# A change to a kernel

A Trainium2 kernel in Tile. Each change is traced through the code before it is run; then its result is given, and at the end why.

## The inputs

From the reference program:

~~~python
D_MODEL = 1024
BATCH = 1
SEQ = 256
DEPTH = 4
N_MIXERS = 3
N_HEADS = 16
HEAD_DIM = 64
ATTN_SCALE = HEAD_DIM ** -0.5
BLOCK = 128
NUM_BUCKETS = 32
MAX_DISTANCE = 2048
RMS_EPS = 1e-6
NEG_INF = -1e30
FORCE_SCORE = 1e9
DIL_CONFIGS = ((128, 1), (512, 4), (2048, 16))
N_DIL = len(DIL_CONFIGS)
A_IN = N_DIL * 3 * N_HEADS * HEAD_DIM
B_KV_HEADS = 2
B_WINDOW = 128
B_IN = (N_HEADS + 2 * B_KV_HEADS) * HEAD_DIM
C_KV_HEADS = 2
CMP_BLOCK = 32
CMP_STRIDE = 16
SEL_BLOCK = 64
N_SELECT = 16
C_WINDOW = 512
CMP_HIDDEN = 256
C_IN = N_HEADS * HEAD_DIM + 6 * C_KV_HEADS * HEAD_DIM + 3 * N_HEADS
D_FF = 2816
CONV_WIDTH = 3
N_A = (DEPTH + 2) // 3
N_B = (DEPTH + 1) // 3
N_C = DEPTH // 3
kernel_name = 'hybrid_dilated_sink_nsa_trunk'
_drawn_inputs = setup_inputs
def setup_inputs(seed: int = 0) -> dict:
    key = jax.random.key(seed)
    ks = jax.random.split(key, 17)
    HQ = N_HEADS * HEAD_DIM
    def nrm(k, shape, scale):
        return jax.random.normal(k, shape, jnp.float32) * scale
    return {
        'x': nrm(ks[0], (BATCH, SEQ, D_MODEL), 1.0),
        'rel_table': nrm(ks[1], (NUM_BUCKETS, N_HEADS), 0.3),
        'norm_gains': 1.0 + nrm(ks[2], (DEPTH, 4, D_MODEL), 0.05),
        'a_w_in': nrm(ks[3], (N_A, D_MODEL, A_IN), D_MODEL ** -0.5),
        'a_w_o': nrm(ks[4], (N_A, HQ, D_MODEL), HQ ** -0.5),
        'b_w_in': nrm(ks[5], (N_B, D_MODEL, B_IN), D_MODEL ** -0.5),
        'b_sinks': nrm(ks[6], (N_B, N_HEADS), 0.5),
        'b_w_o': nrm(ks[7], (N_B, HQ, D_MODEL), HQ ** -0.5),
        'c_w_in': nrm(ks[8], (N_C, D_MODEL, C_IN), D_MODEL ** -0.5),
        'c_cmp_pos': nrm(ks[9], (N_C, 2, CMP_BLOCK, HEAD_DIM), 0.1),
        'c_cmp_w1': nrm(ks[10], (N_C, 2, CMP_BLOCK * HEAD_DIM, CMP_HIDDEN), (CMP_BLOCK * HEAD_DIM) ** -0.5),
        'c_cmp_w2': nrm(ks[11], (N_C, 2, CMP_HIDDEN, HEAD_DIM), CMP_HIDDEN ** -0.5),
        'c_w_o': nrm(ks[12], (N_C, HQ, D_MODEL), HQ ** -0.5),
        'ffn_w_up': nrm(ks[13], (DEPTH, D_MODEL, 2 * D_FF), D_MODEL ** -0.5),
        'ffn_conv_w': nrm(ks[14], (DEPTH, CONV_WIDTH, 2 * D_FF), 0.5),
        'ffn_conv_b': nrm(ks[15], (DEPTH, 2 * D_FF), 0.01),
        'ffn_w_down': nrm(ks[16], (DEPTH, D_FF, D_MODEL), D_FF ** -0.5),
    }
def setup_inputs(seed=0):
    import zlib
    import numpy as np
    out = dict(_drawn_inputs(seed))
    spreads = {}
    factors = {'ffn_conv_b': 3.01}
    for name, (base, spread) in spreads.items():
        noise = np.random.default_rng([zlib.crc32(name.encode()), seed]).standard_normal(out[name].shape)
        drawn = base * np.exp(spread * noise) if base else spread * noise
        out[name] = __import__('jax').numpy.asarray(drawn.astype(out[name].dtype))
    for name, factor in factors.items():
        out[name] = (out[name] * factor).astype(out[name].dtype)
    return out
~~~

## The kernel

This version passes the check below. Parts that the changes do not touch are left out, as marked.

~~~python
import math
from contextlib import ExitStack
import numpy as np
import concourse.bass as bass
import concourse.tile as tile
from concourse import mybir
from concourse.masks import make_identity
F32 = mybir.dt.float32
F32R = mybir.dt.float32r
BF16 = mybir.dt.bfloat16
AF = mybir.ActivationFunctionType
ALU = mybir.AluOpType
AX = mybir.AxisListType
PSUM = bass.MemoryType.PSUM
DRAM = bass.MemoryType.DRAM
P = 128
D = 1024
KB = D // P
S = 256
H = 16
HD = 64
NPAIR = H // 2
DEPTH = 4
N_MIXERS = 3
D_FF = 2816
NFF = D_FF // P
NUM_BUCKETS = 32
MAX_DISTANCE = 2048
EPS = 1e-6
BIG = 1e30
DILATIONS = ((128, 1), (512, 4), (2048, 16))
ROW_B, ROW_C, NROW = 1024, 1408, 1792
SCALE = 0.125
UNIT = 1024
U = 1
EVERY = 1
HOLD = 8
AHEAD = 8
ACT_LAG = 3
RAW = 4
ROWS = [slice(0, 64), slice(64, P)]
TILES = [slice(0, P), slice(P, S)]
TURNS = [slice(0, S, 2), slice(1, S, 2)]
WBUFS = 6
TUNED = {'DUPM': 'pool', 'EVC2': '0', 'EVC3': '0', 'CS': 'gg', 'CM': '13', 'BM': '13', 'FREE': '0', 'EVB1': '0', 'EVB4': '0', 'EVC1': '0', 'EVC4': '0', 'EVF': '0', 'BS': 'gv', 'AS': 'vv', 'AEV': '3', 'TAIL': '2', 'CH1': '1', 'CR4': '0', 'CR6': '0', 'BR4': '0', 'BR6': '1', 'XF': '5', 'XA': '3', 'XB': '3', 'XC': '2', 'PFH': '1', 'WARM': '0', 'RG': 'V', 'ORD': '1', 'E1': '3', 'G1': '1', 'X1': '1', 'GATE': 'G', 'CH0': '0', 'CW0': '9', 'CW1': '9', 'PB': '6', 'PTB': '4', 'VHB': '0', 'VHC': '0', 'BPO': '4', 'CPO': '4', 'BLAG': '1', 'CLAG': '1', 'FDB': 'v', 'FDC': 'v', 'FD': 'v', 'FDL': 'v', 'QB': '5', 'VB': '3', 'PA': '8', 'BA': '2', 'AO': '0', 'AQ': '3', 'AV': '0'}
XF = int(TUNED.get("XF", "3"))
XA = int(TUNED.get("XA", "3"))
XB = int(TUNED.get("XB", "3"))
XC = int(TUNED.get("XC", "2"))
def EV(x):
    return int(TUNED.get("EV" + x, "0" if x == "F" else "1"))
BB = int(TUNED.get("BB", "4"))
FREE = int(TUNED.get("FREE", "1"))
TAIL = int(TUNED.get("TAIL", "2"))
ORD = int(TUNED.get("ORD", "1"))
GATE = TUNED.get("GATE", "D")
PB = int(TUNED.get("PB", "8"))
PTB = int(TUNED.get("PTB", "2"))
VB = int(TUNED.get("VB", "3"))
QBUFS = int(TUNED.get("QB", "6"))
def opt(name, default):
    return TUNED.get(name, default)
MIXER = [i % N_MIXERS for i in range(DEPTH)]
def unit_cols(w, cols):
    return w[:, cols].reshape(KB, P, -1).transpose(1, 0, 2).reshape(P, -1)
def tok_units(w):
    n = w.shape[1]
    k = UNIT // n
    blocks = w.reshape(KB, P, n).transpose(1, 0, 2)
    return [blocks[:, i : i + k].reshape(P, -1) for i in range(0, KB, k)]
def a_units(w_in, w_o):
    HQ = H * HD
    out = []
    def qk(hp):
        for g in range(3):
            for i in range(2):
                c0 = (g * 3 + i) * HQ + hp * P
                out.append(unit_cols(w_in, slice(c0, c0 + P)))
    def v(hp, groups):
        for g in groups:
            c0 = (g * 3 + 2) * HQ + hp * P
            both = w_in[:, c0 : c0 + 2 * P].reshape(KB, P, 2 * P).transpose(1, 0, 2)
            for half in range(2):
                out.append(both[:, 4 * half : 4 * half + 4].reshape(P, -1))
    for hp in (0, 2, 4):
        v(hp, (0,))
    for hp in range(NPAIR):
        qk(hp)
        if hp in (0, 2, 4):
            v(hp, (1, 2))
    v(NPAIR - 2, range(3))
    out += [w_o[k * P : (k + 1) * P] for k in range(KB)]
    return out
def pair_cols(r):
    return np.concatenate([np.arange(r * HD, (r + 1) * HD), np.arange((8 + r) * HD, (9 + r) * HD)])
def b_units(w_in, w_o):
    HQ = H * HD
    out = tok_units(w_in[:, np.concatenate([pair_cols(r) for r in range(4)])])
    out += tok_units(w_in[:, HQ : HQ + 2 * P])
    out += [unit_cols(w_in, pair_cols(r)) for r in range(4, NPAIR)]
    out += [w_o[pair_cols(r)] for r in range(NPAIR)]
    return out
def c_units(w_in, w1, w_o):
    HQ = H * HD
# ... lines 105 to 111 left out
    for i in range(2):
        blocks = w1[i].reshape(16, P, 256)
        for c in range(4):
            out.append(blocks[4 * c : 4 * c + 4].transpose(1, 0, 2).reshape(P, -1))
    out += [unit_cols(w_in, pair_cols(r)) for r in range(4, NPAIR)]
    out += [w_o[pair_cols(r)] for r in range(NPAIR)]
    return out
def ff_units(w_up, w_down):
    out = tok_units(np.concatenate([w_up[:, c : c + P] for c in (0, D_FF, P, D_FF + P)], 1))
    out += tok_units(np.concatenate([w_up[:, c : c + P] for c in (2 * P, D_FF + 2 * P)], 1))
    for i in range(3, NFF):
        out.append(unit_cols(w_up, slice(i * P, (i + 1) * P)))
        out.append(unit_cols(w_up, slice(D_FF + i * P, D_FF + (i + 1) * P)))
    out += [w_down[k * P : (k + 1) * P] for k in range(NFF)]
    return out
def pack_weights(t, layers):
    units = []
    for i in layers:
        j = i // N_MIXERS
        if MIXER[i] == 0:
            units += a_units(t["a_w_in"][j], t["a_w_o"][j])
        elif MIXER[i] == 1:
            units += b_units(t["b_w_in"][j], t["b_w_o"][j])
        else:
            units += c_units(t["c_w_in"][j], t["c_cmp_w1"][j], t["c_w_o"][j])
        units += ff_units(t["ffn_w_up"][i], t["ffn_w_down"][i])
    if len(units) % U:
        units.append(np.zeros_like(units[0]))
    n = len(units) // U
    packed = np.empty((n, P, U, UNIT), np.float32)
    for k, u in enumerate(units):
        packed[k // U, :, k % U] = u
    return packed.reshape(n, P, U * UNIT)
def pack_conv(conv_w, conv_b):
    both = np.concatenate([conv_w, conv_b[:, None]], 1)
    return both.reshape(DEPTH, 4, 2, NFF, P).transpose(0, 4, 3, 2, 1).reshape(DEPTH, P, NFF * 8)
def t5_bucket(d):
    max_exact = NUM_BUCKETS // 2
    df = np.maximum(d, 1).astype(np.float32)
    large = max_exact + (
        np.log(df / np.float32(max_exact)) / np.float32(math.log(MAX_DISTANCE / max_exact)) * np.float32(NUM_BUCKETS - max_exact)
    ).astype(np.int32)
    large = np.minimum(large, NUM_BUCKETS - 1)
    return np.where(d < max_exact, d, large)
# ... lines 156 to 175 left out
    slot = (np.arange(P)[:, None] // 16 == np.arange(8)[None]).astype(np.float32)
    return onehot, np.concatenate([mask_c, any_c, slot], 1).copy()
def halves(first, end):
    cut = max(first, end - 2)
    return [(k, h) for k in range(first, cut) for h in range(2)] + [(k, h) for h in range(2) for k in range(cut, end)]
class Trunk:
    def __init__(self, ctx, tc, ins, out, layers):
        self.tc, self.nc, self.ctx, self.ins, self.out, self.layers = tc, tc.nc, ctx, ins, out, layers
        nc = self.nc
        def pool(name, bufs=1, space=None):
            kw = {} if space is None else {"space": space}
            return ctx.enter_context(tc.tile_pool(name=name, bufs=bufs, **kw))
        self.const = pool("const")
        self.work = pool("work")
        self.small = pool("small", 6)
        self.wpool = pool("weights")
        self.dram = pool("scratch", 1, DRAM)
        self.psum = pool("psum", 1, PSUM)
        self.unit = 0
        self.behind = []
        self.marks = []
        self.defer = None
        self.pre = []
        self.bounds = {}
        self.att_layer = None
        self.pool_every = 0
        self.vhi = 0
    def ps_mm(self, name):
        return self.psum.tile([P, 512], F32, tag="mm", bufs=2, name=name)
    def ps_one(self, name):
        return self.psum2.tile([P, 512], F32, tag="one", bufs=2, name=name)
    def ps_big(self, name):
        return self.psum2.tile([P, 2, 512], F32, tag="big", bufs=1, name=name)
    def ps_tr(self, name):
        return self.psum.tile([P, 512], F32, tag="tr", bufs=2, name=name)
    def ps_ot(self, name):
        return self.psum.tile([P, 512], F32, tag="ot", bufs=2, name=name)
    def ps_y(self, t, name):
        if t == 1 and self.two_banks:
            y = self.ps_big(f"y1_{name}")
            return [y[:, i] for i in range(2)]
        return [(self.ps_mm, self.ps_one)[t](f"y{t}_{i}_{name}") for i in range(2)]
    def split(self, hi, lo, src, engine=None, vh=False):
        if vh:
            self.nc.vector.tensor_copy(hi, src)
        else:
            self.nc.scalar.activation(hi, src, AF.Copy)
        return (engine or self.nc.vector).tensor_tensor(lo, src, hi.bitcast(F32), op=ALU.subtract)
    def load(self, c):
        raw = self.wpool.tile([P, U * UNIT], F32, tag="raw", bufs=RAW, name=f"raw{c}")
        self.nc.sync.dma_start(raw, self.ins["weights"][c])
        return raw
    def next_unit(self, pool=None):
        if self.pre:
            return self.pre.pop(0)
        nc = self.nc
        u = self.unit
        if u in self.at_unit:
            self.at_unit.pop(u)()
        self.unit += 1
        c, j = divmod(u, U)
        self.behind = [x for x in self.behind if u < x[0] + x[2]]
        self.bounds[u] = [ins for first, others, _ in self.behind if u >= first for ins in others]
        with ExitStack() as ctx:
            for ins in self.bounds.pop(u - RAW, ()):
                if self.defer is None:
                    ctx.enter_context(self.tc.issue_after(ins))
            if j == 0:
                self.raw = self.ahead.pop(0) if self.ahead else self.load(c)
        pool, bufs = pool or (self.wpool, WBUFS)
        hi = pool.tile([P, UNIT], F32R, tag="wh", bufs=bufs, name=f"wh{u}")
        lo = pool.tile([P, UNIT], F32R, tag="wl", bufs=bufs, name=f"wl{u}")
        with ExitStack() as ctx:
            for ins in self.bounds[u]:
                if self.defer is None:
                    ctx.enter_context(self.tc.issue_after(ins))
            gp = self.pool_every and u % self.pool_every == 0
            vh = self.vhi and u % self.vhi == 0
            raw = self.raw[:, j * UNIT : (j + 1) * UNIT]
            if self.defer is not None:
                nc.scalar.activation(hi, raw, AF.Copy)
                self.defer.append(lambda: nc.vector.tensor_tensor(lo, raw, hi.bitcast(F32), op=ALU.subtract))
            else:
                self.split(hi, lo, raw, nc.gpsimd if gp else None, vh)
        return hi, lo
    def mm3(self, out, lhs, rhs, start, stop):
        lh, ll = lhs
        rh, rl = rhs
        mm = self.nc.tensor.matmul
        mm(out, lh, rh, start=start, stop=False)
        mm(out, lh, rl, start=False, stop=False)
        return mm(out, ll, rh, start=False, stop=stop)
    def setup(self):
        nc, ins = self.nc, self.ins
        self.h = [self.const.tile([P, D], F32, name=f"h{t}") for t in range(2)]
# ... lines 271 to 283 left out
        self.ident = self.const.tile([P, P], F32, name="ident")
        make_identity(nc, self.ident)
        self.neg_half = self.const.tile([P, 1], F32, name="neg_half")
        nc.gpsimd.memset(self.neg_half, -0.5)
        return gain
    def bias_setup(self):
# ... lines 290 to 292 left out
        self.rows = self.dram.tile([H, NROW], F32, name="rows")
        with self.tc.tile_pool(name="setup", bufs=1) as sp:
            onehot = sp.tile([64, NROW], F32, name="onehot")
            nc.sync.dma_start(onehot, ins["onehot"])
            table = sp.tile([64, 32], F32, name="table")
            nc.gpsimd.memset(table, 1.0)
            nc.sync.dma_start(table[:NUM_BUCKETS, :H], ins["rel_table"])
            rows = sp.tile([H, NROW], F32, name="rows_sb")
# ... lines 301 to 306 left out
    def toeplitz(self, dst, head, first, *dims):
        base = self.rows[0:1, 0:1]
        dims = dims or ([1, P], [1, dst.shape[-1]])
        src = bass.AP(base.tensor, base.offset + head * NROW + first, [list(x) for x in dims])
        self.nc.sync.dma_start(dst, src)
    def rstd(self, ms, name):
        nc = self.nc
        v = self.small.tile([P, 1], F32, tag="v", name=f"v_{name}")
        nc.vector.tensor_scalar(v, ms[:, 0:1], ms[:, 1:2], EPS, op0=ALU.add, op1=ALU.add)
        r = self.small.tile([P, 1], F32, tag="r", name=f"r_{name}")
        self.p_last = nc.gpsimd.tensor_tensor(r, v, self.neg_half, op=ALU.pow)
        return r
    def gain(self, layer, n, place, queue=None):
        pool, tag, bufs = place
        g = pool.tile([P, D], F32, tag=tag, bufs=bufs, name=f"gain{layer}_{n}")
        row = self.ins["norm_gains"][layer, n : n + 1]
        (queue or self.nc.gpsimd).dma_start(g, bass.AP(row.tensor, row.offset, [[0, P], [1, D]]))
        return g
    def square(self, ms, i, x, name):
        junk = self.work.tile([P, 512], BF16, tag="junk", bufs=1, name=f"junk_{name}_{i}")
        return self.nc.scalar.activation(junk, x, AF.Square, scale=D**-0.5, accum_out=ms[:, i : i + 1])
    def post_norm(self, t, y, g, name):
        nc = self.nc
        ms = self.small.tile([P, 2], F32, tag="ms", name=f"ms_{name}")
        z = self.work.tile([P, 2, 512], F32, tag="z", bufs=2, name=f"z_{name}")
        def gained(i):
            nc.vector.tensor_tensor(z[:, i], y[i], g[:, i * 512 : (i + 1) * 512], op=ALU.mult)
# ... lines 334 to 341 left out
    def pre_norm(self, t, g, name):
        nc = self.nc
        ms = self.small.tile([P, 2], F32, tag="ms", name=f"ms_{name}")
        for i in range(2):
            square = self.square(ms, i, self.h[t][:, i * 512 : (i + 1) * 512], name)
        z = self.work.tile([P, D], F32, tag="z", bufs=2, name=f"z_{name}")
        r = self.rstd(ms, name)
        for i in range(2):
            sl = slice(i * 512, (i + 1) * 512)
            last = nc.vector.scalar_tensor_tensor(z[:, sl], in0=self.h[t][:, sl], scalar=r, in1=g[:, sl], op0=ALU.mult, op1=ALU.mult)
        self.last = (square, last)
        return z
# ... lines 354 to 367 left out
    def new_yT(self, name):
        return [self.work.tile([P, KB, S], F32R, tag=f"yT{i}", bufs=1, name=f"yT{i}_{name}") for i in range(2)]
    def proj(self, out, yT, unit):
        hi, lo = (u.rearrange("p (k n) -> p k n", k=KB) for u in unit)
        for k in range(KB):
            last = self.mm3(out, (hi[:, k], lo[:, k]), (yT[0][:, k], yT[1][:, k]), k == 0, k == KB - 1)
        return last
    def proj_tok(self, toks, out, yT, units, nk=4):
        for u, unit in enumerate(units):
            hi, lo = (w.rearrange("p (k n) -> p k n", k=nk) for w in unit)
            for k in range(nk):
                kb = u * nk + k
                x = [y[:, kb, toks] for y in yT]
                last = self.mm3(out, x, (hi[:, k], lo[:, k]), kb == 0, kb == len(units) * nk - 1)
        return last
    def early(self, yT, outs, late, more):
        nc = self.nc
        units = [self.next_unit() for _ in range(6)]
        both = [self.ps_ot(f"early{self.unit}_{t}") for t in range(2)]
        for t in range(2):
            if t == 1:
                late()
            self.proj_tok(TILES[t], both[t], yT, units[:4], 2)
            tok = self.work.tile([P, 512], F32, tag="z", bufs=2, name=f"tok{self.unit}_{t}")
            nc.scalar.activation(tok, both[t], AF.Copy)
            last = self.proj_tok(TILES[t], more[:, t * S : (t + 1) * S], yT, units[4:])
            with self.tc.issue_after(last.ins):
                for n in range(4):
                    nc.tensor.transpose(outs[n][:, t * P : (t + 1) * P], tok[:, n * P : (n + 1) * P], self.ident)
    def turn(self, more, n, after):
        nc = self.nc
        tok = self.work.tile([P, 512], F32, tag="z", bufs=2, name=f"tok{self.unit}")
        tok = tok[:, : 2 * n * P].rearrange("p (t n) -> p t n", t=2)
        nc.scalar.activation(tok, more.rearrange("p (t n) -> p t n", t=2)[:, :, : n * P], AF.Copy)
        out = self.ps_tr(f"turn{self.unit}")
        with ExitStack() as ctx:
# ... lines 404 to 409 left out
    def rows_mm(self, y, xT, unit, half, start, stop):
        sl = slice(half * 512, half * 512 + 512)
        return self.mm3(y[half], xT, (unit[0][:, sl], unit[1][:, sl]), start, stop)
    @staticmethod
    def backwards(x):
        ap = [list(a) for a in x.ap]
        return bass.AP(x.tensor, x.offset + ap[-1][1] - 1, ap[:-1] + [[-1, ap[-1][1]]])
    def stats(self, n, name):
        return [self.small.tile([P, n], F32, tag=f"{w}{n}", bufs=6, name=f"{w}_{name}") for w in ("nm", "den")]
    def exps(self, p, s, bias, st, c, floor=BIG, n=None):
        nc = self.nc
        nm, den = (x[:, c : c + 1] for x in st)
        nc.vector.tensor_tensor_reduce(p if n is None else p[:, :n], s, self.backwards(bias), -SCALE, floor, ALU.add, ALU.min, nm)
        self.marks.append(nc.scalar.activation(p, p, AF.Exp, bias=nm, scale=-1.0, accum_out=den))
    def later(self, mark, n=1):
        self.behind.append((self.unit, [mark.ins], n))
    def scale(self, p, rden, c, more=None, how="v"):
        if how == "a":
            assert more is None
            self.nc.scalar.activation(p, p, AF.Copy, scale=rden[:, c : c + 1])
            return
        eng = self.nc.gpsimd if how == "g" else self.nc.vector
        if more is None:
            eng.tensor_scalar(p, p, rden[:, c : c + 1], None, op0=ALU.mult)
        else:
            eng.tensor_scalar(p, p, rden[:, c : c + 1], more, op0=ALU.mult, op1=ALU.mult)
    def p_transposed(self, parts, name):
        nc = self.nc
        ps = self.ps_tr(f"pT_{name}")
        for i, x in enumerate(parts):
            nc.tensor.transpose(ps[:, i * P : (i + 1) * P], x, self.ident)
        n = len(parts) * P
        pt = self.att.tile([P, 2, self.pt_cols], F32R, tag="pt", bufs=self.pt_bufs, name=f"pt_{name}")
        self.split(pt[:, 0, :n], pt[:, 1, :n], ps[:, :n])
        return pt
    def pv(self, out, v, parts, name, start, stop):
        mm = self.nc.tensor.matmul
        if not self.padded:
            pt = self.p_transposed(parts, name)
            mm(out, v[0], pt[:, :, :S], start=start, stop=False)
            mm(out[:, :, P:], v[1], pt[:, :, S:], start=False, stop=stop)
            return
        pt = self.padded_t(parts, name)
        for kt in range(2):
            sl = slice(0, S) if kt else slice(S, 2 * S)
            for i in range(2):
                mm(out[:, 0], v[kt], pt[i][:, sl], start=start and kt == 0 and i == 0, stop=stop and kt == 1 and i == 1)
    def padded_t(self, parts, name):
        ps = self.ps_tr(f"pT_{name}")
        for i, x in enumerate((parts[2], parts[0], parts[1])):
            self.nc.tensor.transpose(ps[:, i * P : (i + 1) * P], x, self.ident)
        pt = self.pts[self.n_pt % len(self.pts)]
        self.n_pt += 1
        self.split(pt[0][:, P:], pt[1][:, P:], ps[:, : 3 * P])
        return pt
    def fold(self, o, a, ps, name, how):
        nc = self.nc
        me, other = ROWS[a], ROWS[1 - a]
        if self.padded:
            tmp = self.att.tile([P, S], F32, tag="tmp", bufs=2, name=f"tmp_{name}")
# ... lines 470 to 475 left out
        tmp = self.att.tile([P, 2, S], F32, tag="tmp", bufs=int(opt("TB", "1")), name=f"tmp_{name}")
# ... lines 477 to 483 left out
    def att_begin(self, L):
# ... lines 485 to 491 left out
        self.att = self.att_ctx.enter_context(self.tc.tile_pool(name="att", bufs=1))
        self.oT = [self.att.tile([P, NPAIR, S], F32R, name=f"oT{i}") for i in range(2)]
        self.padded = MIXER[L] and opt("PAD" + "ABC"[MIXER[L]], "1") == "1"
        if self.padded:
            self.pts = [[self.att.tile([P, 2 * S], F32R, name=f"pt{n}_{i}") for i in range(2)] for n in range(self.pt_bufs)]
# ... lines 497 to 502 left out
    def p_tiles(self, shapes, name):
        return [self.att.tile([P, *x], F32, tag=f"p{i}", bufs=self.p_bufs, name=f"p{i}_{name}") for i, x in enumerate(shapes)]
    def o_done(self, hp, o, turned=False):
        out = [x[:, hp] for x in self.oT]
        if turned:
            out = [x.rearrange("p (m t) -> p t m", t=2) for x in out]
            o = o.rearrange("p (t m) -> p t m", t=2)
        self.oT_last = self.split(*out, o)
    def out_proj(self, name, more, gains=False, units=()):
        pool = self.att_ctx.enter_context(self.tc.tile_pool(name="more", bufs=1))
        if gains:
            self.prefetch(pool)
        units = list(units)
        y = [None, None]
        def fetch(n):
            while len(units) < n:
                units.append(self.next_unit((pool, more) if len(units) >= NPAIR - more else None))
        self.fetch = fetch
        def part(t, k, half):
            if y[t] is None:
                y[t] = self.ps_y(t, name)
            x = [o[:, k, t * P : (t + 1) * P] for o in self.oT]
            return self.rows_mm(y[t], x, units[k], half, k == 0, k == NPAIR - 1)
        return part, y
    def out_early(self, part, k):
        for half in range(2):
            part(0, k, half)
    def out_done(self, part, y, done, finish):
        for k in range(NPAIR - HOLD):
            for half in range(2):
                part(1, k, half)
        for k, half in halves(done, NPAIR):
            last = part(0, k, half)
        finish(0, y)
        for k, half in halves(NPAIR - HOLD, NPAIR):
            with ExitStack() as ctx:
                if k >= FREE:
                    ctx.enter_context(self.tc.issue_after(self.turned.ins if k >= NPAIR - TAIL else last.ins))
                part(1, k, half)
        finish(1, y)
        self.att_ctx.close()
    def stacked(self, ps):
        nc = self.nc
        x = self.qks[self.n_qk % len(self.qks)]
        self.n_qk += 1
        for a in range(2):
# ... lines 549 to 556 left out
    def mixer_a(self, yT, L, finish, late):
# ... lines 558 to 561 left out
        def proj_qk(hp):
            for g in range(3):
                ps = (self.ps_tr if hp == g == 0 else self.ps_mm)(f"qk{L}_{hp}_{g}")
                for i in range(2):
                    self.proj(ps[:, i * S : (i + 1) * S], yT, self.next_unit())
                qkt[hp, g] = self.stacked(ps)
        def proj_v(jobs, late=None, then=None):
            units = [[self.next_unit() for _ in range(2)] for _ in jobs]
            tiles = [(self.ps_mm, self.ps_mm, self.ps_ot if late else self.ps_mm)[i](f"v{L}_{hp}_{g}") for i, (hp, g) in enumerate(jobs)]
            if late:
                for t in range(2):
                    if t == 1:
                        late()
                    for i in range(len(jobs)):
                        self.proj_tok(TILES[t], tiles[i][:, t * S : (t + 1) * S], yT, units[i])
            for i, (hp, g) in enumerate(jobs):
                if not late:
                    for t in range(2):
                        self.proj_tok((TURNS if g else TILES)[t], tiles[i][:, t * S : (t + 1) * S], yT, units[i])
                v = att.tile([P, 8, P], F32R, tag="v" if g else "v0", bufs=VB if g else 3, name=f"vt{L}_{hp}_{g}")
                self.split(v[:, :, :HD], v[:, :, HD:], tiles[i].rearrange("p (a b) -> p a b", b=HD))
# ... lines 583 to 586 left out
        def logits(hp, a, t):
            name = f"{L}_{hp}_{a}"
            if t == 0:
                probs[hp, a] = [att.tile([P, 4, P], F32, tag="p", bufs=self.p_bufs, name=f"p{name}_{i}") for i in range(2)]
                stats[hp, a] = self.stats(2, name)
            bias = att.tile([P, 4 * P], F32, tag="bias", bufs=int(opt("BA", "3")), name=f"bias{name}_{t}")
            far = bias[:, :S].rearrange("p (g k) -> p g k", g=2)
            head = 2 * hp + a
            self.toeplitz(far, head, 0, (1, P), (S, 2), (1, P))
            self.toeplitz(bias[:, S:], head, 2 * S + t, (2, P), (1, S))
            s = self.ps_big(f"s{name}_{t}").rearrange("p a (u h k) -> p (a u) h k", u=2, h=2)
            for g in range(3):
                x = qkt[hp, g][:, a]
                if g:
                    self.mm_s(s[:, 1 + g], x[:, 0, TURNS[t]], x[:, 1:, TURNS[t]], True, True)
                else:
                    for i in range(2):
                        self.mm_s(s[:, :2, 0], x[:, 0, TURNS[t]], x[:, 1 + i], i == 0, i == 1)
            return s, bias
        def soft(hp, a, t, s, bias):
            p, (nm, den) = probs[hp, a][t], stats[hp, a]
            far = self.backwards(bias[:, :S])
            nc.vector.tensor_tensor(far, s[:, 2:, 1], far, op=ALU.add)
            mn = nm[:, t : t + 1]
            nc.vector.tensor_tensor_reduce(p, s[:, :, 0], self.backwards(bias), -SCALE, BIG, ALU.add, ALU.min, mn)
            self.marks.append(nc.scalar.activation(p, p, AF.Exp, bias=mn, scale=-1.0, accum_out=den[:, t : t + 1]))
        def scaled(hp, a):
            _, den = stats.pop((hp, a))
            nc.vector.reciprocal(den, den)
            for t in range(2):
                self.scale(probs[hp, a][t], den, t, None, opt("AS", "vv")[t])
        def attend_s(hp):
            for a in range(2):
                for t in range(2):
                    soft(hp, a, t, *logits(hp, a, t))
                scaled(hp, a)
        def near_keys(hp, a):
            p = probs[hp, a]
            return self.p_transposed([p[t][:, k] for k in range(2) for t in range(2)], f"{L}_{hp}_{a}_0")
        def near_values(hp, a, ps, pt):
            c = 2 * (hp % 2) + a
            v = [vt[hp, 0][:, 4 * k + c] for k in range(2)]
            pt = pt.rearrange("p h (k t m) -> p h k t m", k=2, t=2)
            nc.tensor.matmul(ps, v[0], pt[:, :, 0], start=True, stop=False)
            nc.tensor.matmul(ps[:, :, :, 64:], v[1], pt[:, :, 1, :, 64:], start=False, stop=False)
        def other_keys(hp, a):
            p = probs.pop((hp, a))
            return self.p_transposed([p[t][:, 2 + g] for g in range(2) for t in range(2)], f"{L}_{hp}_{a}_1")
        def other_values(hp, a, ps, pt):
            c = 2 * (hp % 2) + a
            for g in range(2):
                for t in range(2):
                    x = pt[:, :, (2 * g + t) * P : (2 * g + t + 1) * P]
                    nc.tensor.matmul(ps[:, :, t], vt[hp, 1 + g][:, 4 * t + c], x, start=False, stop=g == t == 1)
        def pv_near(hp, a, ps):
            near_values(hp, a, ps, near_keys(hp, a))
        def pv_far(hp, a, ps):
            other_values(hp, a, ps, other_keys(hp, a))
        def out_tile(hp, a):
            return self.ps_ot(f"ot{L}_{hp}_{a}").rearrange("p (h t m) -> p h t m", h=2, t=2)
        def folded(hp, ots, how):
            o = att.tile([P, S], F32, tag="o", bufs=1, name=f"o{L}_{hp}")
            for a in range(2):
                self.fold(o[ROWS[a]], a, ots[a].rearrange("p h t m -> p h (t m)"), f"{L}_{hp}_{a}", how)
            self.o_done(hp, o, True)
        def attend_pv(hp, how):
            ots = []
            for a in range(2):
                ps = out_tile(hp, a)
                pv_near(hp, a, ps)
                pv_far(hp, a, ps)
                ots.append(ps)
            folded(hp, ots, how)
# ... lines 660 to 662 left out
        qkp = qk_ctx.enter_context(self.tc.tile_pool(name="qk", bufs=1))
        self.qks = [qkp.tile([P, 2, 3, S], F32R, name=f"qk{i}") for i in range(QBUFS)]
# ... lines 665 to 670 left out
        proj_qk(0)
        for hp in range(NPAIR - 2):
            attend_s(hp)
            if hp == 0:
# ... lines 675 to 677 left out
            if hp + 1 in (2, 4):
                proj_v([(hp + 1, 1), (hp + 1, 2)])
        hp, last = NPAIR - 2, NPAIR - 1
        attend_s(hp)
        self.pool_every = int(opt("AQ", "0"))
        proj_qk(last)
        self.pool_every = 0
        units = [self.next_unit() for _ in range(4)]
        with self.tc.manual_schedule(engines={mybir.EngineType.PE, mybir.EngineType.DVE, mybir.EngineType.Activation, mybir.EngineType.Pool}):
            self.defer = []
            tiles = [self.ps_mm(f"v{L}_{hp}_{g}") for g in range(2)]
            turned = {}
            ots = {(k, a): None for k in (hp, last) for a in range(2)}
            def low(n=1):
                for _ in range(n):
                    self.defer.pop(0)()
            def v_part(g, t):
                self.proj_tok((TURNS if g else TILES)[t], tiles[g][:, t * S : (t + 1) * S], yT, units[2 * g : 2 * g + 2])
            def v_split(g):
                v = att.tile([P, 8, P], F32R, tag="v" if g else "v0", bufs=VB if g else 3, name=f"vt{L}_{hp}_{g}")
                self.split(v[:, :, :HD], v[:, :, HD:], tiles[g].rearrange("p (a b) -> p a b", b=HD))
                vt[hp, g] = vt[last, g] = v
            def near(k, a):
                ots[k, a] = out_tile(k, a)
                near_values(k, a, ots[k, a], turned.pop((k, a)))
            def other(k, a):
                other_values(k, a, ots[k, a], turned.pop((k, a)))
            def folding(k, a):
                if a == 0:
                    turned[k] = att.tile([P, S], F32, tag="o", bufs=1, name=f"o{L}_{k}")
                self.fold(turned[k][ROWS[a]], a, ots[k, a].rearrange("p h t m -> p h (t m)"), f"{L}_{k}_{a}", "v")
            units.append(self.next_unit())
            v_part(0, 0)
            soft(last, 0, 0, *logits(last, 0, 0))
            turned[hp, 0] = near_keys(hp, 0)
            low()
            units.append(self.next_unit())
            v_part(0, 1)
            x = logits(last, 0, 1)
            v_split(0)
            soft(last, 0, 1, *x)
            tiles.append(self.ps_mm(f"v{L}_{hp}_2"))
            turned[hp, 1] = near_keys(hp, 1)
            low()
            v_part(1, 0)
            soft(last, 1, 0, *logits(last, 1, 0))
            near(hp, 0)
            turned[hp, 0] = other_keys(hp, 0)
            held = [self.next_unit()]
            scaled(last, 0)
            low()
            v_part(1, 1)
            held.append(self.next_unit())
            x = logits(last, 1, 1)
            near(hp, 1)
            soft(last, 1, 1, *x)
            v_split(1)
            turned[hp, 1] = other_keys(hp, 1)
            low()
            qk_ctx.close()
            part, y = self.out_proj(f"o{L}", XA, True, held)
            v_part(2, 0)
            self.fetch(3)
            scaled(last, 1)
            low()
            self.fetch(4)
            v_part(2, 1)
            low()
            v_split(2)
            self.fetch(5)
            for k in range(3):
                part(0, k, 0)
            for a in range(2):
                other(hp, a)
                folding(hp, a)
                turned[last, a] = near_keys(last, a)
            low()
            self.fetch(6)
            for k in range(3):
                part(0, k, 1)
            near(last, 0)
            turned[last, 0] = other_keys(last, 0)
            low()
            self.fetch(7)
            self.out_early(part, 3)
            near(last, 1)
            turned[last, 1] = other_keys(last, 1)
            self.o_done(hp, turned.pop(hp), True)
            low()
            self.fetch(8)
            self.out_early(part, 4)
            other(last, 0)
            folding(last, 0)
            low()
            part(0, 5, 0)
            other(last, 1)
            folding(last, 1)
            self.o_done(last, turned.pop(last), True)
            self.pre = [self.next_unit()]
            low()
            part(0, 5, 1)
            self.out_early(part, 6)
            assert not self.defer
            self.defer = None
        self.behind.append((self.unit, [self.oT_last.ins], 4))
        self.out_done(part, y, NPAIR - 1, finish)
    def proj_pair(self, yT, r, q, then=None):
        ps = (self.ps_tr if then else self.ps_mm)(f"q{self.unit}")
        for i in range(2):
            last = self.proj(ps[:, i * S : (i + 1) * S], yT, self.next_unit())
            if then and i == 0:
                then(last)
        self.q_done(q, r, ps)
    def q_done(self, q, r, ps):
        for a in range(2):
            me, other = ROWS[a], ROWS[1 - a]
            src = ps[me].rearrange("p (r s) -> p r s", r=2)
            self.nc.scalar.activation(q[me, r : r + 2, a], src, AF.Copy)
            self.nc.vector.tensor_tensor(q[other, r : r + 2, a], src, q[me, r : r + 2, a].bitcast(F32), op=ALU.subtract)
    def k_done(self, kd, kl, ps):
        nc = self.nc
        src = ps.rearrange("p (i s) -> p i s", s=S)
        for a in range(2):
            for half in range(2):
                nc.scalar.activation(kd[ROWS[half], :, a], src[ROWS[a]], AF.Copy)
            me = ROWS[a]
            nc.vector.tensor_tensor(kl[me, :, a], src[me], kd[me, :, a].bitcast(F32), op=ALU.subtract)
    def mm_s(self, out, q, k, start, stop):
        with ExitStack() as ctx:
            if self.s_last is not None and ORD:
                ctx.enter_context(self.tc.issue_after(self.s_last.ins))
            self.s_last = self.nc.tensor.matmul(out, q, k, start=start, stop=stop)
    def qk(self, out, q, k, kl):
        self.mm_s(out, q, k, True, False)
        self.mm_s(out, q, kl, False, True)
    def ps_s(self, one, name):
        return [(self.ps_one if one else self.ps_mm)(f"s{name}_{i}") for i in range(2)]
    def early_q(self, yT, q, late, more):
        tiles = [self.ps_mm(f"q{self.unit}_{r}") for r in range(2)]
        self.early(yT, [x[:, i * S : (i + 1) * S] for x in tiles for i in range(2)], late, more)
        return tiles
    def pairs(self, yT, q, attend_s, attend_pv, L, finish, hook=None):
# ... lines 820 to 823 left out
        for r in range(NPAIR):
# ... lines 825 to 829 left out
            X = "BC"[MIXER[L] - 1]
            G = lambda k, d: int(TUNED.get(X + k, d))
# ... lines 832 to 843 left out
            if r == 1:
                self.pool_every = EV("C4" if MIXER[L] == 2 else "B4")
                self.vhi = int(TUNED.get("VH" + X, "0"))
                part, y = self.out_proj(f"o{L}", XB if MIXER[L] == 1 else XC)
            while part and self.n_out < min(NPAIR, 2 * r):
                self.later(self.marks[-1 - per])
                self.n_out += 1
                self.fetch(self.n_out)
            if r >= 1:
                attend_pv(r - 1)
            while r >= G("PO", 4) and done < r - G("LAG", 1):
                self.out_early(part, done)
                done += 1
        attend_pv(NPAIR - 1)
        self.later(self.marks[-1], 4)
        self.pool_every = self.vhi = 0
        self.out_done(part, y, done, finish)
    def mixer_b(self, yT, L, finish, late):
# ... lines 862 to 864 left out
        sink = att.tile([P, H], F32, name="sink")
        row = ins["b_sinks"][L // N_MIXERS : L // N_MIXERS + 1]
        nc.sync.dma_start(sink, bass.AP(row.tensor, row.offset, [[0, P], [1, H]]))
        nsink = att.tile([P, H], F32, name="nsink")
        nc.scalar.activation(nsink, sink, AF.Copy, scale=-1.0)
        q = att.tile([P, NPAIR, 2, S], F32R, name="q")
        more = self.ps_one(f"kv{L}")
        tiles = self.early_q(yT, q, late, more)
        self.prefetch(att)
        self.bias_setup()
        kd, kl = (att.tile([P, 1, 2, S], F32R, name=x) for x in ("kd", "kl"))
        v = att.tile([P, 2, 2, 2, P], F32R, name="v")
        probs, stats, scores, turns, outs, sums = {}, {}, {}, {}, {}, {}
        def new_p(r):
            stats[r] = self.stats(4, f"{L}_{r}")
            for a in range(2):
                p = att.tile([P, P + S + 2], F32, tag="p", bufs=self.p_bufs, name=f"p{L}_{r}_{a}")
                ends = p[:, P : P + 1]
                ends = bass.AP(ends.tensor, ends.offset, [list(ends.ap[0]), [S + 1, 2]])
                own = nsink[:, r + 8 * a : r + 8 * a + 1]
                nc.gpsimd.tensor_copy(ends, bass.AP(own.tensor, own.offset, [list(own.ap[0]), [0, 2]]))
                probs[r, a] = [p[:, : P + 1], p[:, P + 1 :]]
        def logits(r):
            ss = self.ps_s(True, f"{L}_{r}")
            for a in range(2):
                s = scores[r, a] = ss[a].rearrange("p (t k) -> p t k", t=2)
                for t in range(2):
                    nc.tensor.matmul(s[:, t], q[:, r, a, TILES[t]], kd[:, 0, a], start=True, stop=False)
                    nc.tensor.matmul(s[:, t], q[:, r, a, TILES[t]], kl[:, 0, a], start=False, stop=True)
        def soft(r, a):
            head = r + 8 * a
            bias = att.tile([P, 1, S], F32, tag="bias", bufs=BB, name=f"bias{L}_{r}_{a}")
            self.toeplitz(bias[:, 0], head, ROW_B)
            s = scores.pop((r, a))
            for t in range(2):
                n = (t + 1) * P
                self.exps(probs[r, a][t], s[:, t, :n], bias[:, 0, :n], stats[r], 2 * a + t, nsink[:, head : head + 1], n)
        def scaled(r, a):
            den = stats[r][1]
            nc.vector.reciprocal(den[:, 2 * a : 2 * a + 2], den[:, 2 * a : 2 * a + 2])
            for t in range(2):
                n = (t + 1) * P
                sc = den[:, 2 * a + t : 2 * a + t + 1]
                sc = bass.AP(sc.tensor, sc.offset, [list(sc.ap[0]), [0, n]])
                nc.gpsimd.tensor_tensor(probs[r, a][t][:, :n], probs[r, a][t][:, :n], sc, op=ALU.mult)
        def turned(r, a):
            pp = probs.pop((r, a))
            ps = turns[r, a] = self.ps_tr(f"pT{L}_{r}_{a}")
            for i, x in enumerate((pp[1][:, P:S], pp[0][:, :P], pp[1][:, :P])):
                nc.tensor.transpose(ps[:, i * P : (i + 1) * P], x, self.ident)
            outs[r, a] = self.pts[self.n_pt % len(self.pts)]
            self.n_pt += 1
            nc.scalar.activation(outs[r, a][0][:, P:], ps[:, : 3 * P], AF.Copy)
        def turned_low(r, a):
            hi, lo = outs[r, a]
            nc.vector.tensor_tensor(lo[:, P:], turns.pop((r, a))[:, : 3 * P], hi[:, P:].bitcast(F32), op=ALU.subtract)
        def values(r):
            o = sums[r] = self.ps_ot(f"ot{L}_{r}")[:, :S]
            for a in range(2):
                pt = outs.pop((r, a))
                for kt in range(2):
                    sl = slice(0, S) if kt else slice(S, 2 * S)
                    self.mm3(o, [v[:, kt, a, i] for i in range(2)], [x[:, sl] for x in pt], a == kt == 0, a == kt == 1)
        ahead = [self.next_unit() for _ in range(2)]
        part, y = self.out_proj(f"o{L}", XB)
        with self.tc.manual_schedule(engines={mybir.EngineType.PE, mybir.EngineType.DVE, mybir.EngineType.Activation, mybir.EngineType.Pool}):
            nc.scalar.activation(self.small.tile([P, 1], F32, tag="warm", bufs=1, name=f"warm{L}"), self.neg_half, AF.Exp)
# ... lines 932 to 990 left out
    def compress(self, att, ps, L, kc, vc, slot):
        nc, ins = self.nc, self.ins
        posT = att.tile([P, 2, 32], F32, name="posT")
        nc.sync.dma_start(posT, ins["cmp_pos"])
        w2 = att.tile([P, 2, 2, P], F32, name="w2")
        nc.sync.dma_start(w2, ins["cmp_w2"])
        cT = att.tile([P, 2, S + 32], F32, name="cT")
        nc.gpsimd.memset(cT[:, :, S:], 0.0)
        nc.scalar.activation(cT[:, :, :S], ps.rearrange("p (a b) -> p a b", a=2), AF.Copy)
        hid = att.tile([32, 2, 256], F32, name="hid")
        for i in range(2):
            xf = att.tile([P, 16, 2, 16], F32, tag="xf", bufs=1, name=f"xf{i}")
# ... lines 1003 to 1010 left out
            xs = [att.tile([P, 16, 32], F32R, tag=f"xs{j}", bufs=2, name=f"xs{i}_{j}") for j in range(2)]
# ... lines 1012 to 1024 left out
        hidT = att.tile([P, 2, 32], F32, name="hidT")
        if "T" in GATE: self.first = [nc.vector.tensor_copy(hidT.rearrange("p a b -> p (a b)"), ps[:, :64]), g1]
        else: self.first = [nc.scalar.activation(hidT.rearrange("p a b -> p (a b)"), ps[:, :64], AF.Copy)]
        hidV = att.tile([P, 2, 4, 32], F32, name="hidV")
# ... lines 1029 to 1048 left out
        vhl = att.tile([P, P], F32R, name="vhl")
# ... lines 1050 to 1052 left out
    def mixer_c(self, yT, L, finish, late):
# ... lines 1054 to 1056 left out
        self.cst = att.tile([P, 280], F32, name="cst")
        nc.gpsimd.dma_start(self.cst, ins["masks"])
        slot = self.cst[:, 272:280]
        kc = [att.tile([P, 2, 32], F32R, name=f"kc{i}") for i in range(2)]
        for x in kc:
            nc.gpsimd.memset(x.bitcast(F32), 0.0)
        vc = att.tile([P, 8, P], F32R, name="vc")
        q = att.tile([P, NPAIR, 2, S], F32R, name="q")
        more = self.ps_one(f"v{L}")
# ... lines 1066 to 1069 left out
        v = att.tile([P, 8, P], F32R, name="v")
# ... lines 1071 to 1078 left out
        kd, kl = (att.tile([P, 2, 2, S], F32R, name=x) for x in ("kd", "kl"))
# ... lines 1080 to 1084 left out
        gT = self.work.tile([P, D], F32, tag="z", bufs=2, name="gT")[:, :S]
# ... lines 1086 to 1089 left out
        gate = att.tile([P, 2, 3 * H], F32, name="gate")
        nc.vector.tensor_scalar(gate, ps[:, :S].rearrange("p (t n) -> p t n", t=2)[:, :, : 3 * H], 0.5, 0.5, op0=ALU.mult, op1=ALU.add)
        self.pool_every = EV("C2")
        with self.tc.tile_pool(name="cmp", bufs=1) as cp:
            self.compress(cp, cc, L, kc, vc, slot)
        flats, pcs, probs = {}, {}, {}
        def compressed(c):
            lT = self.work.tile([P, D], F32, tag="z", bufs=2, name=f"lT{c}")[:, :S]
# ... lines 1098 to 1107 left out
            n = att.tile([P, 2, 8, 16], F32, tag="nc", bufs=1, name=f"nc{c}")
# ... lines 1109 to 1111 left out
            m = self.small.tile([P, 16], F32, tag="m16", bufs=2, name=f"mc{c}")
# ... lines 1113 to 1116 left out
            den = self.small.tile([P, 16], F32, tag="d16", bufs=2, name=f"dc{c}")
# ... lines 1118 to 1128 left out
        def weights(c):
            flat = flats.pop(c)
            ps = getattr(self, "ps_" + TUNED.get("PC", "tr"))(f"pc{L}_{c}")
            for t in range(2):
                nc.tensor.transpose(ps[:, t * P : (t + 1) * P], flat[:, t * P : (t + 1) * P], self.ident)
            pc = att.tile([P, 2, S], F32R, tag="pc", bufs=2, name=f"pc{c}")
            self.split(pc[:, 0], pc[:, 1], ps[:, :S])
            pcs[c] = pc
        def attend_s(r):
            for a in range(2):
                name = f"{L}_{r}_{a}"
                head = r + 8 * a
                bias = att.tile([P, 1, S], F32, tag="bias", bufs=BB, name=f"bias{name}")
# ... lines 1142 to 1152 left out
                CS = TUNED.get("CS", "vv")
                if "g" in CS:
                    gsel = gate[:, :, H + head : H + head + 1]
                    gsel = bass.AP(gsel.tensor, gsel.offset, [list(gsel.ap[0]), [3 * H, 2], [H, 2]])
                    rg = self.small.tile([P, 4], F32, tag="rg", bufs=4, name=f"rg_{name}")
# ... lines 1158 to 1169 left out
        def attend_pv(r):
            o = att.tile([P, S], F32, tag="o", bufs=1, name=f"o{L}_{r}")
# ... lines 1172 to 1190 left out
    def ffn(self, yT, L, finish, late):
        nc = self.nc
        with self.tc.tile_pool(name="ffn", bufs=1) as fp:
            cw = fp.tile([P, NFF, 2, 4], F32, name="cw")
            nc.sync.dma_start(cw, self.ins["conv"][L])
            act = [fp.tile([P, NFF, S], F32R, name=f"act{i}") for i in range(2)]
            def activate(i, ps):
                c = fp.tile([P, 2, S], F32, tag="c", bufs=2, name=f"c{L}_{i}")
# ... lines 1199 to 1207 left out
                g = fp.tile([P, S], F32, tag="g", bufs=2, name=f"g{L}_{i}")
# ... lines 1209 to 1228 left out
            def part(t, k, unit, half):
                x = [a[:, k, t * P : (t + 1) * P] for a in act]
                return self.rows_mm(y[t], x, unit, half, k == 0, k == NFF - 1)
# ... lines 1232 to 1246 left out
    def run(self):
# ... lines 1248 to 1250 left out
        def enter(t, L, n):
            if t == 0:
                state["yT"] = self.new_yT(f"{L}_{n}")
            z = self.pre_norm(t, gains[L, n], f"pre{L}_{n}_{t}")
            if t == 0:
                self.transpose_in(0, z, state["yT"], f"{L}_{n}_0")
            return z
# ... lines 1258 to 1266 left out
        for n, L in enumerate(self.layers):
            for sub in range(2):
                yT, zs, was = state["yT"], z, name
                def late():
                    self.transpose_in(1, zs[1], yT, f"{was}_1")
                def prefetch(pool):
                    place = (pool, "gain", 2)
                    gains[L, 1 + 2 * sub] = self.gain(L, 1 + 2 * sub, place)
                    if nxt:
                        gains[nxt] = self.gain(*nxt, place)
# ... lines 1277 to 1280 left out
                def finish(t, y):
                    self.post_norm(t, y[t], gains[L, 1 + 2 * sub], f"post{L}_{sub}_{t}")
                    self.turned = None
                    if nxt:
                        z.append(enter(t, *nxt))
                        if t == 0:
                            self.behind.append((self.unit + (4 if sub else 2), [x.ins for x in self.last], AHEAD))
                    else:
                        nc.sync.dma_start(self.out[0, t * P : (t + 1) * P], self.h[t])
                self.two_banks = sub == 0 and MIXER[L] == 0
                with self.tc.tile_pool(name=f"psum{L}_{sub}", bufs=1, space=PSUM) as self.psum2:
# ... lines 1292 to 1297 left out
def trunk_kernel(tc, ins, out, layers=tuple(range(DEPTH))):
    with ExitStack() as ctx:
        Trunk(ctx, tc, ins, out, layers).run()
# ... lines 1301 to 1317 left out
def kernel(**inputs):
# ... lines 1319 to 1323 left out
    for name, a in lay_out(inputs).items():
        a = np.ascontiguousarray(a)
        arrays[f"in_{name}_dram"] = a
        aps[name] = nc.dram_tensor(f"in_{name}_dram", a.shape, mybir.dt.from_np(a.dtype), kind="ExternalInput").ap()
    out = nc.dram_tensor("out_0_dram", (1, S, D), F32, kind="ExternalOutput").ap()
# ... lines 1329 to 1333 left out
~~~

## The check

Each version is built for the chip and then run in the instruction-level simulator with its race detector on. The run must end, and the outputs must be finite and agree with the reference within bounds. A version can fail by a data race, a semaphore race, a deadlock, NaN or inf, wrong values, a read of memory that it has not written, or a refusal by the build. The simulator fills memory that was never written with NaN and refuses most reads of bytes that still belong to an earlier tile. Tile gives a tile its slot at its first write; tiles of one tag take their slots in the order in which the code first writes them, while other ready work may be reordered; a deadlock over slots is found when the kernel is built. The race detector takes semaphore waits and drains, with what follows from them, as order. Queue order serves between TensorE's matmuls and transposes, except in the row-tile case below; on another engine it does not order a compute instruction's write after an earlier compute instruction's read, whatever the distance. It also counts as data races, when nothing orders them, two engines on one PSUM bank and 32-partition quadrant, reads included; two matmuls from different row tiles of one tiling mode into one bank and quadrant; and two Pool instructions in which different Q7 cores both read or both write the same 16 partitions, the cores being counted from each operand's start partition. A wait on an engine's compute instruction covers its earlier compute instructions. Most reads of SBUF or PSUM bytes last written under another tensor's name are refused, padding included.

## Change 1, to the kernel above

~~~diff
--- before.py
+++ after.py
@@ -195,7 +195,6 @@
         self.behind = []
         self.marks = []
         self.defer = None
-        self.pre = []
         self.bounds = {}
         self.att_layer = None
         self.pool_every = 0
@@ -226,8 +225,6 @@
         self.nc.sync.dma_start(raw, self.ins["weights"][c])
         return raw
     def next_unit(self, pool=None):
-        if self.pre:
-            return self.pre.pop(0)
         nc = self.nc
         u = self.unit
         if u in self.at_unit:
@@ -512,11 +509,11 @@
         pool = self.att_ctx.enter_context(self.tc.tile_pool(name="more", bufs=1))
         if gains:
             self.prefetch(pool)
-        units = list(units)
+        units, held = list(units), bool(units)
         y = [None, None]
         def fetch(n):
             while len(units) < n:
-                units.append(self.next_unit((pool, more) if len(units) >= NPAIR - more else None))
+                units.append(self.next_unit((pool, more) if NPAIR - more <= len(units) + held < NPAIR else None))
         self.fetch = fetch
         def part(t, k, half):
             if y[t] is None:
@@ -709,61 +706,62 @@
             units.append(self.next_unit())
             v_part(0, 0)
             soft(last, 0, 0, *logits(last, 0, 0))
+            low()
             turned[hp, 0] = near_keys(hp, 0)
-            low()
             units.append(self.next_unit())
             v_part(0, 1)
             x = logits(last, 0, 1)
             v_split(0)
             soft(last, 0, 1, *x)
+            low()
             tiles.append(self.ps_mm(f"v{L}_{hp}_2"))
             turned[hp, 1] = near_keys(hp, 1)
-            low()
+            held = [self.next_unit()]
             v_part(1, 0)
             soft(last, 1, 0, *logits(last, 1, 0))
+            low()
             near(hp, 0)
             turned[hp, 0] = other_keys(hp, 0)
-            held = [self.next_unit()]
             scaled(last, 0)
-            low()
+            held.append(self.next_unit())
             v_part(1, 1)
-            held.append(self.next_unit())
             x = logits(last, 1, 1)
             near(hp, 1)
+            v_split(1)
             soft(last, 1, 1, *x)
-            v_split(1)
+            low()
             turned[hp, 1] = other_keys(hp, 1)
-            low()
             qk_ctx.close()
             part, y = self.out_proj(f"o{L}", XA, True, held)
+            self.fetch(3)
             v_part(2, 0)
-            self.fetch(3)
+            low()
             scaled(last, 1)
-            low()
             self.fetch(4)
             v_part(2, 1)
             low()
             v_split(2)
-            self.fetch(5)
             for k in range(3):
                 part(0, k, 0)
+            self.fetch(5)
             for a in range(2):
                 other(hp, a)
                 folding(hp, a)
                 turned[last, a] = near_keys(last, a)
-            low()
+                if a == 0:
+                    low()
             self.fetch(6)
             for k in range(3):
                 part(0, k, 1)
+            low()
             near(last, 0)
             turned[last, 0] = other_keys(last, 0)
-            low()
             self.fetch(7)
             self.out_early(part, 3)
+            low()
             near(last, 1)
             turned[last, 1] = other_keys(last, 1)
             self.o_done(hp, turned.pop(hp), True)
-            low()
             self.fetch(8)
             self.out_early(part, 4)
             other(last, 0)
@@ -773,8 +771,6 @@
             other(last, 1)
             folding(last, 1)
             self.o_done(last, turned.pop(last), True)
-            self.pre = [self.next_unit()]
-            low()
             part(0, 5, 1)
             self.out_early(part, 6)
             assert not self.defer
~~~

### Trace

1. Hunks, in order.
 - `__init__` drops `self.pre`.
 - `next_unit` drops the pop from `self.pre`.
 - `out_proj`: `held` is a bool, and the pool test becomes `NPAIR - more <= len(units) + held < NPAIR`. This touches tags wh/wl in the pools "weights" (6 slots) and "more" (XA = 3).
 - `mixer_a`: `low()`, `next_unit`, `fetch` and `v_split(1)` move inside the manual schedule, and the early fetch of one FFN unit goes with its `low()`. Tags touched: wh, wl, raw, v, mm.

2. Does any printed reader of `self.pre` survive? The printed uses were the initialiser, the two lines in `next_unit` and the assignment in `mixer_a`; all four are gone. Parts of mixer_b, ffn and run are left out, so they are not judged.

3. Count of deferred halves. With `self.defer = []`, appends come from v4, v5, held w0 and w1, and then `fetch(3)` to `fetch(8)` giving w2 to w7. That makes 10. Calls of `low()`: after soft(0,0), soft(0,1), soft(1,0), soft(1,1), v_part(2,0), v_part(2,1), inside the loop at a == 0, after the part(0,k,1) loop, after out_early 3, and the kept one after `folding(last, 0)`. That also makes 10, so `assert not self.defer` holds.

4. Could `pop(0)` meet an empty list, or a matmul read a lo not yet written?
 - low 1 and 2 write v4 and v5, each fetched just before; the reader is v_part(2,*).
 - low 3 writes w0, fetched before v_part(1,0); low 4 writes w1, fetched before v_part(1,1).
 - low 5 writes w2 after `self.fetch(3)`; low 6 writes w3 after `fetch(4)`. The first readers, part(0,0..2,0), come after low 6.
 - low 7 writes w4 (after `fetch(5)`) and is read by out_early 4; low 8 writes w5, read by part(0,5,0).
 - low 9 writes w6, read by out_early 6; low 10 writes w7, read only in out_done.
 Every lo precedes its reader in code, and the list is never empty.

5. Pool choice. With held = 1 and more = 3, `5 <= len + 1 < 8` picks len 4, 5, 6: w4, w5, w6 go to "more", three tiles on three slots. w7 goes to "weights". With held = 0 the upper bound is never reached, since fetch stops at 8, so layers B and C keep their choice. No slot count grows.

6. Is there a cycle over the 6 wh/wl slots, the engines following code order? The sequence is q0..q5, v0..v5, w0..w3, w7. w0 and w1 replace v0 and v1, last read in v_part(0,1), which precedes both held fetches and low 3 and 4. w2 and w3 replace v2 and v3, last read in v_part(1,1), before `fetch(3)`. w7 replaces v4, last read in v_part(2,1), before `fetch(8)`. All these waits point backwards.

7. After the block, f0 takes v5's slot, f1 to f4 those of w0 to w3, and f5 that of w7, where formerly it was w4's. w7 is read last by part(1,7,*). Does that wait on f5? The parts at k >= 6 are held by `self.turned.ins`; its setting line is left out, but `finish(0, y)` calls `enter`, which involves layer-0-half transposes and no FFN unit in the printed lines. f5's readers, in `early`, are coded after out_done. The order is acyclic.

8. raw has 4 slots; a load waits for hi and lo of four units earlier. Pending lows never exceed two (w4, for instance, is pending alone until a == 0), so the older lo is always already coded. The lambda captures local `raw`, `hi` and `lo`, not `self.raw`.

9. `v_split(1)` before soft(last,1,1): it reads tiles[1], finished by v_part(1,1) just above, and writes tag v, whose old holder belongs to earlier pairs. `*x` sits in the one "big" slot, and no other "big" tile is written before soft reads it. y0_0 takes the mm slot freed by v_split(1) and y0_1 the one freed by v_split(2); both precede part(0,0,0).

10. near_keys, other_keys, near and other keep their mutual order, so the pt, tr and ot slots turn as formerly. "more" opens after `qk_ctx.close()`, and the last qk read, logits(last,1,1), is earlier.

11. `self.behind.append((self.unit, [self.oT_last.ins], 4))` now starts at f0. The edge affects the DVE lo only, and oT_last precedes it without needing f0. finish(0)'s bound starts at `self.unit + 2`, that is f2; pre_norm 0 needs y0 alone. No cycle arises.

12. Weighing: nothing found fails. The riskiest change is w7 in the rotating six, closed by v_part(2,1) standing before `self.fetch(8)`. What remains is the unseen code around unit callbacks. The forecast is a pass.

Verdict before the run: it passes the check (chance of passing: 90 in 100).

### Result

The version passed the check.

## Why change 1 passed

A near version deadlocked:

~~~text
DeadlockException: Deadlock detected!
Tile wh79_3602 (needed by I-3604, InstActivation from kernel.py::253) is waiting for a slot of tag 'wh' of pool 'more' (bufs=3); all of that tag's slots are held by wh76_3511, wh77_3551, wh78_3577.
Tile raw83_3802 (needed by I-3803, InstDMACopy from kernel.py::225) is waiting for a slot of tag 'raw' of pool 'weights' (bufs=4); all of that tag's slots are held by raw79_3600, raw80_3784, raw81_3790, raw82_3796.
If the tiles on a line above must be live at the same time, raise bufs= for their tag or give some of them another tag.
  line 1325, in kernel: with _tile.TileContext(nc, schedule_with_timeline_sim=True) as tc:
~~~

From that version to this one:

~~~diff
--- before.py
+++ after.py
@@ -514,5 +514,5 @@
         def fetch(n):
             while len(units) < n:
-                units.append(self.next_unit((pool, more) if NPAIR - more <= len(units) + held < NPAIR + held else None))
+                units.append(self.next_unit((pool, more) if NPAIR - more <= len(units) + held < NPAIR else None))
         self.fetch = fetch
         def part(t, k, half):
~~~

The riskiest place is w7, the eighth output weight. `NPAIR - more <= len(units) + held < NPAIR` with `held` true and XA = 3 sends list lengths 4, 5 and 6 (w4, w5, w6) to pool "more", which has three "wh" slots. At length 7 the sum is 8, so w7 goes to "weights". There the six slots go to v0..v5, w0..w3 take over those of v0..v3, and w7 takes v4's, free after `v_part(2, 1)`, which stands before `self.fetch(8)`.

The near version's bound, `NPAIR + held`, is 9, so w7 joins "more" as a fourth tile. Its message shows this: wh79 waits while wh76, wh77 and wh78 hold the slots. Layer 0's first 72 units are Q, K and V (6 + 48 + 12 + 6 in `a_units`), so these are w7 and w4, w5, w6.

w4 is last read by `part(1, 4, ...)` in `out_done`. With FREE = 0 and TAIL = 2, that part sits under `issue_after(... last.ins)`, where `last` is `part(0, 7, 1)`, a reader of w7. So w4's slot waits on w7, and w7 on a slot. The rule that a tag's tiles share `bufs` slots comes from the message. The stalled raw83 likely follows, since raw79 still awaits its cast into wh79.

On a chip. No chip run of this version is shown, and a pass in the simulator leaves that open.

The trace in hindsight. The forecast was right. Step 5 decided it: lengths 4, 5, 6 fill "more" and w7 goes to "weights", exactly where the near version differs. Step 6 closes w7's new slot. Recounted: ten deferred halves and ten `low()` calls; f5 now takes w7's slot and formerly w4's. Step 7 rested on the unseen line that sets `self.turned`, and step 9 on unseen earlier holders of tag "v"; step 2 left readers of `self.pre` in omitted lines open. The pass settles these for the build and the simulator.

To carry over. When a change moves which loop indices draw from a small side pool, count the tiles sent there with the list's starting length included, and check whether every holder's last read is ordered after a reader of the extra tile.
